# A change to a kernel

A Trainium2 kernel in raw Bass. Each change is traced through the code before it is run; then its result is given, and at the end why.

## The inputs

From the reference program:

~~~python
D_MODEL = 2048
BATCH = 1
SEQ = 256
DEPTH = 2
CHUNK = 64
N_A_LAYERS = DEPTH // 2
N_B_LAYERS = DEPTH - N_A_LAYERS
MEM_LEN = 256
MEM_HEADS = 4
MEM_WIDTH = D_MODEL // 4
MEM_HEAD_DIM = MEM_WIDTH // MEM_HEADS
MAIN_WIDTH = D_MODEL - MEM_WIDTH
SSM_HEAD_DIM = 64
SSM_HEADS = MAIN_WIDTH // SSM_HEAD_DIM
SSM_GROUPS = 4
SSM_STATE = 128
CONV_WIDTH = 4
SSM_CONV_DIM = MAIN_WIDTH + 2 * SSM_GROUPS * SSM_STATE
IN_A_WIDTH = MAIN_WIDTH + SSM_CONV_DIM + SSM_HEADS + MEM_WIDTH
DT_MIN = 1e-3
DT_MAX = 1e-1
ATTN_HEAD_DIM = 64
ATTN_HEADS = MAIN_WIDTH // ATTN_HEAD_DIM
KV_HEADS = 4
WINDOW = 128
WINDOW_CHUNKS = WINDOW // CHUNK
ROPE_THETA = 10000.0
IN_B_WIDTH = MAIN_WIDTH + MEM_WIDTH
KV_WIDTH = 2 * KV_HEADS * ATTN_HEAD_DIM
PEER_HEADS = 8
PEER_KEYS = 128
PEER_EXPERTS = PEER_KEYS * PEER_KEYS
PEER_QUERY_DIM = 128
PEER_TOPK = 16
PEER_BLOCK = 128
DEEPNORM_ALPHA = (2.0 * DEPTH) ** 0.25
DEEPNORM_BETA = (8.0 * DEPTH) ** -0.25
LN_EPS = 1e-5
RMS_EPS = 1e-5
~~~

The reference program's inputs, by name, type and shape:

~~~text
x: float32 [1, 256, 2048]
mem: float32 [1, 256, 2048]
positions: int32 [1, 256]
w_in_a: float32 [1, 2048, 4632]
conv_w: float32 [1, 4, 2560]
conv_b: float32 [1, 2560]
dt_bias: float32 [1, 24]
a_log: float32 [1, 24]
d_skip: float32 [1, 24]
ssm_norm_g: float32 [1, 1536]
w_kv_shared: float32 [2048, 512]
w_in_b: float32 [1, 2048, 2048]
attn_sinks: float32 [1, 24]
w_mem_kv: float32 [2, 2048, 1024]
w_out: float32 [2, 2048, 2048]
ln_g: float32 [2, 2, 2048]
ln_b: float32 [2, 2, 2048]
peer_wq: float32 [2, 2048, 1024]
peer_subkeys: float32 [2, 8, 2, 128, 64]
peer_u: float32 [2, 16384, 2048]
peer_v: float32 [2, 16384, 2048]
~~~

## The kernel

This version passes the check below. Parts that the changes do not touch are left out, as marked.

~~~python
import itertools
import concourse.bass as bass
from concourse import mybir
F32 = mybir.dt.float32
F32R = mybir.dt.float32r
U32 = mybir.dt.uint32
I32 = mybir.dt.int32
BF16 = mybir.dt.bfloat16
ALU = mybir.AluOpType
ACT = mybir.ActivationFunctionType
AX = mybir.AxisListType
P = 128
TOK = 256
NT = TOK // P
D = 2048
KC = D // P
# ... lines 17 to 24 left out
MAIN = 1536
MC = MAIN // P
GROUPS = 4
GC = MC // GROUPS
SSM_HEADS = 24
# ... lines 30 to 33 left out
PEER_H = 8
KEYS = 128
TOPK = 16
# ... lines 37 to 43 left out
S_MEM, S_INA, S_OUT, S_WQ, S_EXP, S_INB = 16, 36, KC, PEER_H, KEYS, 20
P_MEM = 0
P_INA = P_MEM + 2 * S_MEM
P_OUT0 = P_INA + 2 * S_INA
# ... lines 48 to 50 left out
P_INB = P_V0 + 2 * S_EXP
P_OUT1 = P_INB + 2 * S_INB
# ... lines 53 to 66 left out
C_DSKIP = C_CONVB + XBC_C
C_NORMG = C_DSKIP + MC
C_LN = C_NORMG + MC
C_FREQ = C_LN + 4 * 2 * KC
C_COLS = C_FREQ + 1
R_EPS = C_COLS
PAR = R_EPS + 2
# ... lines 74 to 93 left out
KEPT = HEAD_TRIPS * BODY
# ... lines 95 to 105 left out
LATE, SEEN = TOK - 64, TOK - 64 + P
LATE_SINK, EARLY_SINK = 0, SEEN + 1
LATE_AT, EARLY_AT = 1, 1 + LATE
SLAB_TRIG, SLAB_VTR, SLAB_SIN, SLAB_ROPE, SLAB_KDUP = 2, 4, 4, 5, 7
# ... lines 110 to 115 stand in the diff
Q_MEM, Q_SWA = 4, 8
def rope_chunk(n):
    return n if n < 2 else n - 2 + Q_SWA
def ropes_at(k):
    return (0, 1) if k == SLAB_ROPE else (k - 1 - Q_SWA + 2,) if Q_SWA < k <= S_INB else ()
class Chain:
    def __init__(self, eng, sem, settled=None):
        self.settled = settled
        self.eng, self.sem, self.n = eng, sem, 0
    def value(self):
        return self.n
    def mark(self, ins):
        ins.then_inc(self.sem, 1)
        self.n += 1
    def sync(self):
        self.eng.wait_ge(self.sem, self.value())
# ... lines 132 to 134 left out
    def settle_link(self, ins):
        self.mark(ins)
        self.settle()
    def link(self, ins):
        self.mark(ins)
        self.sync()
def build(nc, dram):
    ctxs = []
    def sem(name):
        c = nc.semaphore(name)
        ctxs.append(c)
        return c.__enter__()
    at = [(nc.sbuf_base + 31) // 32 * 32]
    def sb(name, shape, dt, offset=None):
# ... lines 149 to 151 left out
        if offset is None:
            offset = at[0]
            at[0] += (size + 31) // 32 * 32
        return nc.alloc_sbuf_tensor_at(name, shape, dt, offset=offset)
    arena_at = at[0]
# ... lines 157 to 166 left out
    act_l, act_h = act[:, :, 0:TOK], act[:, :, TOK:2 * TOK]
    ffn_dup, ffn_l, ffn_h = act[:, :, 0:NS], act[:, :, NS:NS + ND], act[:, :, NS + ND:NS + 2 * ND]
    hot_at = act_at - (BODY - HOUT) * ND * 4
    at[0] = max(at[0], hot_at + 2 * 2 * 4 * P * 4)
# ... lines 171 to 173 left out
    iota = sb("iota", [P, P], F32)[:, :]
    par = sb("par", [P, PAR], F32)
# ... lines 176 to 178 left out
    ident = ident_r.bitcast(F32)
    assert at[0] <= nc.sbuf_usable_end, at[0]
    epsc = par[:, R_EPS:R_EPS + 1]
    def A(off, *shape, dt=F32):
        n = 1
        for k in shape:
            n *= k
        assert off + n <= ARENA
        v = arena[:, off:off + n]
        if dt is not F32:
            v = v.bitcast(dt)
        names = "abcd"[:len(shape)]
        if len(shape) == 1:
            return v
        return v.rearrange(f"p ({' '.join(names)}) -> p {' '.join(names)}",
                           **{c: k for c, k in zip(names[1:], shape[1:])})
    psc = nc.psum_tensor("ps", [P, 8, 512], F32)
    ctxs.append(psc)
    ps = psc.__enter__()
    proj = A(0, S_INA, PITCH)
    xc = A(9360, XBC_C, TOK)
    cat = A(14480, KC, TOK)
# ... lines 201 to 203 left out
    xdt = A(21648, NT, SSM_HEADS, 64)
    cbm = A(24720, GROUPS, 384)
    ex = A(2560, 4, 384)
    mt = A(27024, 4, 384)
# ... lines 208 to 214 stand in the diff
    adt_r = nc.alloc_sbuf_tensor_at("adt_r", [P, 2, 48], F32R, offset=arena_at + 4 * 26512)
    dtw_f = nc.alloc_sbuf_tensor_at("dtw_r", [P, (KC + 2) * 2 * SSM_HEADS], F32R, offset=arena_at + 4 * 9360)
    dtw_r = dtw_f[:, :].rearrange("p (c w h) -> p c w h", w=2, h=SSM_HEADS)
# ... lines 218 to 224 left out
    vn1 = A(22672, NT, TOK)
# ... lines 226 to 233 left out
    xn = A(0, NT, D)
    xt = A(4096, KC, TOK)
    lnst = A(20200, NT, 4, 6)
    lnmv = A(20300, NT, 8)
# ... lines 238 to 251 left out
    gsm_s = par[:, R_EPS + 1:R_EPS + 2]
# ... lines 253 to 260 left out
    gate_t = par[:, R_DTB:R_DTB + ND]
# ... lines 262 to 267 left out
    eps_set, ident_loaded = sem("eps_set"), sem("ident_loaded")
# ... lines 269 to 272 left out
        sem(n) for n in ("dt_ready", "dtx_ready", "dte_ready", "dtl_in", "dtl_ready"))
# ... lines 274 to 276 left out
    xst_ready, xdt_ready = sem("xst_ready"), sem("xdt_ready")
    row_ready, ex_ready, m_ready = (sem(n) for n in ("row_ready", "ex_ready", "m_ready"))
    dtwh_ready, dtw_ready = sem("dtwh_ready"), sem("dtw_ready")
    dtc_ready, dtc_evac = sem("dtc_ready"), sem("dtc_evac")
# ... lines 281 to 286 stand in the diff
    ident_ready = sem("ident_ready")
    bank_ready = sem("bank_ready")
    var_ready, std_ready, rstd_ready = sem("var_ready"), sem("std_ready"), sem("rstd_ready")
    xn0_ready, xn1_ready = sem("xn0_ready"), sem("xn1_ready")
# ... lines 291 to 294 left out
        sem(n) for n in ("gd_ready", "ge_ready", "sel_ready", "selt_ready", "selt_evac"))
    onehot_ready, hot_ready, g_ready, g_evac, g_mul = (
        sem(n) for n in ("onehot_ready", "hot_ready", "g_ready", "g_evac", "g_mul"))
# ... lines 298 to 314 left out
    ATT = [[(0, m) for m in range(2)], [(0, m) for m in range(2)] + [(1, c) for c in range(MC)]]
# ... lines 316 to 328 left out
    def _(sp):
# ... lines 330 to 349 left out
        sp.dma_start(ident_in, dram["ident"]).then_inc(ident_loaded, 16)
# ... lines 351 to 356 left out
        sp.dma_start(par[:, 0:R_END], dram["rows"].partition_broadcast(P)).then_inc(consts_in, 16)
        sp.dma_start(lcon[:, 0:2, :], dram["tri"]).then_inc(l0_in, 16)
# ... lines 359 to 406 left out
        queries(1, row_inb + S_INB + S_OUT, P_WQ1)
# ... lines 408 to 414 left out
    def _(act):
        own = Chain(act, act_own)
        def hi(p, j):
            if p >= RING:
                act.wait_ge(piece_used, p - (RING - 1))
            act.wait_ge(raw_full[p // 2 % RAW_SLABS], 16 * (p // 2 // RAW_SLABS + 1))
            if p == 1:
                act.wait_ge(half_in, 16)
            nc.scalar.activation(wh[:, j, :], raw_piece(p), ACT.Copy).then_inc(hi_ready, 1)
        def t_stage(p0, t0, n, evac, done=0, beside=None, last=None, between=None, through=False):
            def close(k, bank, *pieces):
                take_side(p0, k, bank)
                for q, j in pieces[:1]:
                    hi(q, j)
                if between is not None:
                    between(k)
                if last is not None and k == n - 1:
# ... lines 432 to 434 left out
                for q, j in pieces[1:]:
                    hi(q, j)
            for j in range(done, RING):
                hi(p0 + j, j)
            for k in range(n):
                if last is not None and k == n - 1:
                    last(0)
                q = 2 * k + RING
                close(k, k % 2, *((p0 + q + e, (q + e) % RING) for e in range(2) if through or k < n - 2))
                if beside is not None:
                    beside(k)
        def take_side(p0, k, bank, n=TOK):
            act.wait_ge(piece_used, k * 2 + (p0 + 2))
            nc.scalar.activation(cross[:, 0:n], ps[:, bank, n:2 * n], ACT.Copy).then_inc(cross_out, 1)
        def copy_out(dst):
# ... lines 450 to 460 stand in the diff
            nc.scalar.activation(xh[:, q * CQ:(q + 1) * CQ, :], in_raw[:, q * CQ:(q + 1) * CQ, :],
                                 ACT.Copy).then_inc(xh_ready, 1)
        def exps(layer, k):
# ... lines 464 to 466 left out
            for u in range(4):
                keys = with_sink(s, u) if ATT[layer][k][0] else ssb[:, s, u, :]
                last = nc.scalar.activation(keys, keys, ACT.Exp,
                                            bias=asm[:, s, 1, u:u + 1], accum_out=asm[:, s, 2, u:u + 1])
# ... lines 471 to 474 left out
        def pt_copy(layer, k):
# ... lines 476 to 480 left out
            nc.scalar.activation(pt[:, g % 2, :, 0:n], ps[:, 4:6, 0:n], ACT.Copy).then_inc(pt_evac, 1)
        def o_copy(layer, k, bank):
# ... lines 483 to 485 left out
            if swa:
                nc.scalar.activation(cat[:, c, :], ps[:, bank, 0:TOK], ACT.Copy,
                                     scale=1.0 / ALPHA).then_inc(o_evac, 1)
            else:
                nc.scalar.activation(cat[:, MC + 2 * c:MC + 2 * c + 2, :],
                                     ps[:, bank, :].rearrange("p (a b) -> p a b", a=2),
                                     ACT.Copy, scale=1.0 / ALPHA).then_inc(o_evac, 1)
        def norm(n, p_end, p_next):
            if n < 3:
                hi(p_next, 0)
            for q in range(QX) if n % 2 else ():
                act.wait_ge(bank_ready, NORM_BANKS * n + 2 * q + 1)
                nc.scalar.activation(y_tile[NS:P, q * 512:(q + 1) * 512], ps[0:NS, q, :], ACT.Copy).then_inc(up_moved, 1)
            if n < 3:
                hi(p_next + 1, 1)
            act.wait_ge(var_ready, n + 1)
            nc.scalar.activation(lnmv[:, :, 2:3], lnmv[:, :, 1:2], ACT.Sqrt, bias=epsc,
                                 scale=ALPHA * ALPHA).then_inc(std_ready, 1)
            act.wait_ge(rstd_ready, n + 1)
            for b, e in XN_PARTS:
                summed = (y_tile[:, b * 512:e * 512] if n % 2
                          else ps[:, b:e, :].rearrange("p a b -> p (a b)"))
                nc.scalar.activation(xn[:, 0, b * 512:e * 512], summed,
                                     ACT.Identity, bias=lnmv[:, 0, 4:5], scale=lnmv[:, 0, 3:4]).then_inc(xn0_ready, 1)
            if n < 3:
                hi(p_next + 2, 2)
            for q in range(QX):
                b = 2 * q
                act.wait_ge(xtr_ready, 8 * n + b + 1)
                for c in (2 * b, 2 * b + 1):
                    gain, shift = C_LN + 2 * n * KC + c, C_LN + (2 * n + 1) * KC + c
                    nc.scalar.activation(xt[:, c, :], ps[:, b, (c % 2) * TOK:(c % 2 + 1) * TOK], ACT.Identity,
                                         bias=par[:, shift:shift + 1], scale=par[:, gain:gain + 1])\
                        .then_inc(xta_ready, 1)
                if n < 3:
                    act.wait_ge(xta_ready, 8 * n + 2 * (q + 1))
                    act.wait_ge(xtd_ready, 8 * n + 2 * (q + 1))
                    nc.scalar.activation(xh[:, q * CQ:(q + 1) * CQ, :], xt[:, q * CQ:(q + 1) * CQ, :],
                                         ACT.Copy).then_inc(xh_ready, 1)
        def scores_out(layer, h):
            act.wait_ge(sc_ready, PEER_H * layer + h + 1)
            b = 2 + 2 * (h % 3)
            nc.scalar.activation(sc.rearrange("p (t h) w k -> p t h w k", t=NT)[:, :, h],
                                 ps[:, b:b + 2, 0:TOK].rearrange("p w (t k) -> p t w k", t=NT),
                                 ACT.Copy).then_inc(sc_evac, 1)
# ... lines 531 to 535 left out
        def experts(layer, u0, v0, t0):
# ... lines 537 to 546 left out
            def gates_out(q):
                act.wait_ge(g_ready, q + (layer * QUADS + 1))
                nc.scalar.activation(gate_of[:, :, 4 * q:4 * q + 4],
                                     ps[:, 2 + q % 4, :].rearrange("p (t i) -> p i t", t=4)[:, KEPT:, :],
                                     ACT.Copy).then_inc(g_evac, 1)
# ... lines 552 to 585 left out
            for b in range(4):
                act.wait_ge(xr_ready, 4 * layer + b + 1)
                nc.scalar.activation(xrep[:, b * 512:(b + 1) * 512], ps[:, 2 + b, :], ACT.Copy).then_inc(xr_evac, 1)
# ... lines 589 to 591 left out
            for w in range(2):
                act.wait_ge(selt_ready, layer * 3 + w + 1)
                nc.scalar.activation(sel_t[:, w, :], ps[:, 2 + w, NS:TOK], ACT.Copy).then_inc(selt_evac, 1)
            act.wait_ge(selt_ready, layer * 3 + 3)
            nc.scalar.activation(gate_t, ps[:, 6, NS:TOK], ACT.Copy).then_inc(selt_evac, 1)
# ... lines 597 to 602 left out
            def v_trip(i, kept):
                for s in range(2):
                    for e in range(2):
                        hi(i * RING + (v0 + 2 * s + e), 2 * s + e)
                    if kept:
                        source = h_kept[:, i * 2 + s, :]
                    else:
                        act.wait_ge(act_ready, i * 2 + (layer * (S_EXP - KEPT) - KEPT + s + 1))
                        source = act_t[:, s, :]
                    nc.scalar.activation(ffn_h[:, s, :], source, ACT.Copy).then_inc(acth_ready, 1)
                    nc.scalar.activation(ffn_dup[:, s, :], source[:, 0:NS], ACT.Copy).then_inc(dup_ready, 1)
# ... lines 614 to 621 left out
            nc.scalar.activation(low_t[0:NS, :], vacc[NS:P, :], ACT.Copy).then_inc(low_moved, 1)
# ... lines 623 to 637 left out
        nc.scalar.activation(dtw_r[:, 0:KC, 0, :], dtw[:, :, :], ACT.Copy).then_inc(dtwh_ready, 1)
        nc.scalar.activation(dtw_r[:, KC:KC + 2, 0, :], dtw[:, 0:2, :], ACT.Copy).then_inc(dtwh_ready, 1)
        nc.scalar.activation(dtw_r[:, KC:KC + 2, 1, :], dtw[:, 0:2, :], ACT.Copy).then_inc(dtwh_ready, 1)
        t_stage(P_MEM, T_MEM, S_MEM, copy_out(lambda k: kvt_all[:, k, :]), done=RING, last=next_input)
        for j in range(RING):
            hi(P_INA + j, j)
        for n in range(4):
            act.wait_ge(vtr_ready, n + 1)
            dst = vn[:, n, :] if n < 2 else vn_spill[:, n - 2, :]
            nc.scalar.activation(dst, ps[:, 2 + n, :], ACT.Copy).then_inc(vn_ready, 1)
        nc.scalar.activation(kvt[:, 0:4, :], kvt_all[:, 0:4, :], ACT.Copy).then_inc(vn_ready, 1)
        act.wait_ge(spill_done, 32)
        act.wait_ge(vn_ready, 5)
        def beside_ina(k):
            if k == A_EXP:
                act.wait_ge(dtx_ready, 1)
                own.mark(nc.scalar.activation(dts[:, 2, :], dts[:, 1, :], ACT.Exp, scale=-1.0))
                nc.scalar.activation(dts[:, 4, 0:24], par[:, R_ALOG:R_ALOG + 24], ACT.Exp).then_inc(dte_ready, 1)
                own.sync()
                nc.scalar.activation(dts[:, 3, :], dts[:, 2, :], ACT.Ln, bias=1.0).then_inc(dtl_ready, 1)
            if k == A_ADT + 1:
                act.wait_ge(adt_ready, 1)
                nc.scalar.activation(adt_r[:, 0, :], dts[:, 6, :], ACT.Copy).then_inc(adth_ready, 1)
            if k == XBC_C:
                act.wait_ge(conv_done, 1)
                nc.scalar.activation(xc[:, MC:XBC_C, :], xc[:, MC:XBC_C, :], ACT.Silu).then_inc(silu_done, 1)
            if k == XBC_C + 1:
                nc.scalar.activation(xc[:, 0:MC, :], xc[:, 0:MC, :], ACT.Silu).then_inc(silu_done, 1)
            if k == A_CB:
                for g in range(GROUPS):
                    act.wait_ge(cb_ready, g + 1)
                    nc.scalar.activation(cbm[:, g, P:2 * P], ps[:, 2 + g, P:2 * P], ACT.Copy).then_inc(cbo_ready, 1)
# ... lines 670 to 681 left out
                early = proj[:, A_Z:A_SILU, LPAD:LPAD + TOK]
                nc.scalar.activation(early, early, ACT.Silu).then_inc(silu_done, 1)
        def ina_out(k, bank):
            nc.scalar.activation(proj[:, k, LPAD:LPAD + TOK], ps[:, bank, 0:TOK],
# ... lines 686 to 691 stand in the diff
            if h >= 4:
                act.wait_ge(m_ready, h - 3)
            bias = (dts[:, 7, h:h + 1], dts[:, 8, h:h + 1], dts[:, 7, 24 + h:25 + h])
            for b in range(3):
                ins = nc.scalar.activation(ex[:, s, b * P:(b + 1) * P], ps[:, bank, b * P:(b + 1) * P], ACT.Exp,
                                           bias=bias[b])
                if b < 2:
# ... lines 699 to 716 stand in the diff
        norm(1, P_INB, P_INB)
        def beside_inb(k):
            if k == SLAB_SIN:
                act.wait_ge(trig_in, 1)
                nc.scalar.activation(cs[:, :, :], ang[:, 0:2, :], ACT.Sin).then_inc(cossin_ready, 1)
            if k == SLAB_VTR + 1:
                act.wait_ge(vtr1_ready, 1)
                nc.scalar.activation(vn1_mid[0:64, :], ps[0:64, 7, 0:TOK], ACT.Copy).then_inc(vn1_ready, 1)
                nc.scalar.activation(vn1[:, :, :], ps[:, 6, :].rearrange("p (a b) -> p a b", a=2), ACT.Copy)\
                    .then_inc(vn1_ready, 1)
            if k == SLAB_KDUP:
                for a in range(KV_HEADS // 2):
                    act.wait_ge(kdup_ready, 2 * a + 2)
                    nc.scalar.activation(kdup[:, 2 * a:2 * a + 2, :],
                                         ps[:, 4 + a, :].rearrange("p (a b) -> p a b", a=2),
                                         ACT.Copy).then_inc(kdup_evac, 1)
# ... lines 733 to 739 left out
        t_stage(P_INB, T_INB, S_INB, copy_out(lambda k: proj1[:, k, :]), done=AHEAD, beside=beside_inb)
# ... lines 741 to 750 left out
        n_stage(P_OUT1, S_OUT, lambda i, s: cat[:, i * 2 + s, :])
# ... lines 752 to 756 left out
    def _(pe):
        def mm(out, lhs, rhs, start, stop, **kw):
            return nc.tensor.matmul(out, lhs, rhs, start=start, stop=stop, **kw)
# ... lines 760 to 763 left out
        def slab_t(piece, slab, par_, s4, first=False, x_from=None, then=None, lone=False, t0=0, side_t0=None):
# ... lines 765 to 769 left out
            for e in range(2):
                j = (2 * s4 + e) % RING
                pe.wait_ge(lo_ready, piece + (e + 1))
                for k in range(KC // 2):
                    kc = e * (KC // 2) + k
                    if x_from is not None and kc % CQ == 0:
# ... lines 776 to 780 left out
                if e == 0 and not lone:
                    fold(slab - 1, 1 - par_, t0 if side_t0 is None else side_t0)
                if then is not None:
                    then(e)
        def t_stage(p0, t0, n, x_count, closed=True, second=None):
            lead = t0 == 0
            for s in range(2):
                if lead and s == 1:
                    pe.wait_ge(ident_ready, 1)
                slab_t(p0 + 2 * s, t0 + s, s, s, first=lead, x_from=QX * (x_count - 1) if s == 0 else None,
                       lone=s == 0, then=second if s else None)
            with pe.Fori(1, n // 2) as i:
                for s in range(2):
# ... lines 794 to 802 stand in the diff
                    a_h, a_l = (a[:, s, t * P:(t + 1) * P] for a in (act_h, act_l))
                    for q in range(2):
                        out = ps[:, 4 * t + 2 * e + q, :]
                        w_hi, w_lo = (w[:, j, q * 512:(q + 1) * 512] for w in (wh, wl))
                        mm(out, a_h, w_hi, False, False, skip_group_check=True)
                        mm(out, a_h, w_lo, False, False, skip_group_check=True)
                    for q in range(2):
                        last = mm(ps[:, 4 * t + 2 * e + q, :], a_l, wh[:, j, q * 512:(q + 1) * 512], False, False,
                                  skip_group_check=True)
                last.then_inc(piece_used, 1)
        def last_slabs_n(piece, chunk):
            def products(s, e, t, q):
                a_h, a_l = (a[:, s, t * P:(t + 1) * P] for a in (act_h, act_l))
# ... lines 816 to 820 left out
            banks = [(t, q) for t in range(NT) for q in range(2)]
            pe.wait_ge(actl_ready, chunk + 1)
            pe.wait_ge(lo_ready, piece + 1)
# ... lines 824 to 826 left out
            pe.wait_ge(actl_ready, chunk + 2)
            pe.wait_ge(lo_ready, piece + 3)
# ... lines 829 to 831 left out
            pe.wait_ge(lo_ready, piece + 4)
# ... lines 833 to 840 left out
        def inject(bank):
            t = bank // 4
            for k in range(4):
                out = ps[:, bank, k * P:(k + 1) * P]
# ... lines 845 to 854 stand in the diff
        def slab_v(piece, chunk, dup, s):
            pe.wait_ge(actl_ready, chunk + 1)
            pe.wait_ge(dup_ready, dup)
            both, a_h, a_l = act[:, s, 0:2 * NS], ffn_h[:, s, NS:ND], ffn_l[:, s, NS:ND]
            for e in range(2):
                j = 2 * s + e
                pe.wait_ge(lo_ready, piece + (e + 1))
# ... lines 862 to 870 left out
        def last_slabs_v(piece, chunk, dup):
# ... lines 872 to 882 left out
            pe.wait_ge(actl_ready, chunk + 1)
            pe.wait_ge(dup_ready, dup)
            pe.wait_ge(lo_ready, piece + 1)
# ... lines 886 to 889 left out
            pe.wait_ge(actl_ready, chunk + 2)
            pe.wait_ge(dup_ready, dup + 1)
            pe.wait_ge(lo_ready, piece + 3)
# ... lines 893 to 896 left out
            pe.wait_ge(lo_ready, piece + 4)
# ... lines 898 to 954 left out
        def outs(layer, k, bank, free):
# ... lines 956 to 960 left out
            if swa:
                kv = 2 * c // (ATT_HEADS // KV_HEADS)
                of = slice(kv * 64, kv * 64 + 64)
                p0, p1 = pt[:, g % 2, 0, :], pt[:, g % 2, 1, :]
# ... lines 965 to 990 left out
        def queries(layer, p0, t0, x_count):
            for k in range(S_WQ):
                def then(e, k=k):
                    if e and k:
                        scores(layer, k - 1, t0)
                slab_t(p0 + 2 * k, t0 + k, k % 2, k, x_from=QX * (x_count - 1) if k == 0 else None, then=then,
                       lone=k == 0)
        def experts(layer, u0, v0, t0):
# ... lines 999 to 1007 left out
            def trip(i, slabs, first=False, spreads=False):
                for s in range(slabs):
                    then = None
                    if first and s == 0:
                        def then(e):
                            if e:
                                scores(layer, PEER_H - 1, t0 - S_WQ)
                    if spreads:
                        def then(e, s=s):
                            if 2 * s + e in Q_PIECE:
                                spread((i - SPREAD0) * Q_TRIP + Q_PIECE.index(2 * s + e))
# ... lines 1019 to 1091 left out
        def beside_ina(k, e):
            if k == A_CS and e:
                pe.wait_ge(adt_ready, 1)
                mm(ps[:, 6, 0:48], tri, dts[:, 6, :], True, True)
                mm(ps[:, 6, 64:88], strict, dts[:, 6, 0:24], True, True).then_inc(cs_ready, 1)
# ... lines 1097 to 1102 left out
            if k == A_XST and e:
                pe.wait_ge(silu_done, 2)
                pe.wait_ge(cbm_ready, GROUPS)
# ... lines 1106 to 1130 left out
        for k in range(A_PLAIN, S_INA):
            def beside(e, k=k):
                beside_ina(k, e)
            slab_t(P_INA + 2 * k, T_INA + k, k % 2, k, then=beside)
# ... lines 1135 to 1138 left out
        def rows(h):
            if h >= 2:
                pe.wait_ge(ex_ready, h - 1)
            bank = ps[:, 6 + h % 2, :]
            for k in range(2):
                a0, a1 = (adt_r[:, k, t * 24 + h:t * 24 + h + 1].broadcast_to([P, P]) for t in range(NT))
                mm(bank[:, 0:P], a0, tri_r[:, 0, :], k == 0, False, skip_group_check=True)
# ... lines 1146 to 1153 stand in the diff
                rows(h0 + 2)
                rows(h1 + 2)
            if c == 0:
                pe.wait_ge(evac_done, T_INA + S_INA)
            pe.wait_ge(m_ready, h1 + 1)
            if c >= 2:
                pe.wait_ge(y_done, c - 1)
            y0, y1 = ps[0:64, c % 2, 0:TOK], ps[64:P, c % 2, 0:TOK]
            mm(y0, xdt[:, 0, h0, :], mt[:, h0 % 4, 0:TOK], True, False)
# ... lines 1163 to 1178 stand in the diff
        to_dims(1)
        def beside_inb(k):
            if k == SLAB_VTR:
                pe.wait_ge(evac_done, T_INB + 4)
                for t in range(NT):
                    for c in range(2):
                        nc.tensor.transpose(ps[:, 6, t * TOK + c * P:t * TOK + (c + 1) * P],
                                            proj1[:, 2 + c, t * P:(t + 1) * P], ident)
                for c in range(2):
                    last = nc.tensor.transpose(ps[0:64, 7, c * P:(c + 1) * P], proj1[:, 2 + c, 64:P], ident)
# ... lines 1189 to 1212 left out
        for k in range(S_INB):
            g = k - SLAB_GROUP
            def then(e, k=k, g=g):
                if e == 0 and g == 1:
                    pe.wait_ge(kdup_evac, KV_HEADS // 2)
                    pe.wait_ge(vn1_ready, 2)
                if e == 0 and g >= 1:
                    turns(1, g - 1)
                if e == 0 and g >= 0:
                    group_scores(g, 2)
                if e == 1:
                    if g >= 1:
                        outs(1, g - 1, 6, n0 + g - 1)
                    beside_inb(k)
            slab_t(P_INB + 2 * k, T_INB + k, k % 2, k, x_from=3 * QX if k == 0 else None, then=then, lone=k == 0)
# ... lines 1228 to 1237 left out
        inject(2)
        inject(3)
# ... lines 1240 to 1242 left out
        inject(0)
        inject(1)
        turns(1, g + 1)
        outs(1, g + 1, 7, n0 + g)
        inject(4)
        inject(5)
        pe.wait_ge(o_evac, n0 + g + 1)
# ... lines 1250 to 1256 stand in the diff
        to_dims(3)
    @block.gpsimd
    def _(pool):
# ... lines 1260 to 1280 left out
    def _(dve):
        own = Chain(dve, dve_own, dve_settled)
        v = nc.vector
        def lo(p, j):
            dve.wait_ge(hi_ready, p + 1)
            v.tensor_tensor(wl[:, j, :], raw_piece(p), wh[:, j, :].bitcast(F32), ALU.subtract).then_inc(lo_ready, 1)
        def ahead(p0):
            for n in range(AHEAD):
                lo(p0 + n, n)
        def split_t(p0, n, done=0):
            for p in range(p0 + done, p0 + 2 * n):
                lo(p, p % RING)
# ... lines 1293 to 1295 left out
        def low_quarter(src, n, q):
            part = slice(q * CQ, (q + 1) * CQ)
            dve.wait_ge(xh_ready, QX * n + q + 1)
            v.tensor_tensor(xl[:, part, :], src[:, part, :], xh[:, part, :].bitcast(F32), ALU.subtract)\
                .then_inc(x_ready, 1)
# ... lines 1301 to 1308 stand in the diff
                    act_low(source(i, s), i * 2 + (c0 + s), act_l[:, s, :], act_h[:, s, :])
        def top(layer, k, bank):
            swa, c = ATT[layer][k]
            g = ATT0[layer] + k
# ... lines 1313 to 1315 left out
            if swa:
                sink = par[:, R_SINK + 2 * c:R_SINK + 2 * c + 2].unsqueeze(2).broadcast_to([P, 2, 2])
# ... lines 1318 to 1321 left out
            if swa:
                mask = rcon[:, 3 * P:].unsqueeze(1).broadcast_to([P, 2, SEEN])
                own.link(v.scalar_tensor_tensor(out=flat[:, :, LATE_AT:EARLY_SINK], in0=ps[:, bank:bank + 2, 0:SEEN],
                                                scalar=64 ** -0.5, in1=mask, op0=ALU.mult, op1=ALU.add))
                of = mx.rearrange("p (a b) -> p b a", a=2)
                own.mark(v.tensor_reduce(of[:, 1, :], flat[:, :, LATE_SINK:EARLY_AT], AX.X, ALU.max))
                own.link(v.tensor_reduce(of[:, 0, :], flat[:, :, EARLY_AT:EARLY_SINK + 1], AX.X, ALU.max))
            else:
                own.link(v.tensor_scalar(flat, ps[:, bank:bank + 2, :], MEM_D ** -0.5, None, ALU.mult))
                own.link(v.tensor_reduce(mx, ssb[:, s, :, :], AX.X, ALU.max))
            v.tensor_scalar(negm, mx, -1.0, None, ALU.mult).then_inc(negm_ready, 1)
        def normalise(layer, k):
# ... lines 1334 to 1338 left out
            own.link(v.reciprocal(den, den))
            if ATT[layer][k][0]:
                of, flat = den.rearrange("p (a b) -> p a b", a=2), both_heads(s)
                late, early = flat[:, :, LATE_AT:EARLY_AT], flat[:, :, EARLY_AT:EARLY_SINK]
                v.tensor_tensor(late, late, of[:, :, 1:2].broadcast_to([P, 2, LATE]), ALU.mult).then_inc(pn_ready, 1)
                v.tensor_tensor(early, early, of[:, :, 0:1].broadcast_to([P, 2, P]), ALU.mult).then_inc(pn_ready, 1)
                return
            v.tensor_tensor(ssb[:, s, :, :], ssb[:, s, :, :], den.unsqueeze(2).broadcast_to([P, 4, TOK]),
                            ALU.mult).then_inc(pn_ready, 1)
        def att_own(layer, g):
            n = 1
            for l, groups in enumerate(ATT):
                n += 2 * SSM_HEADS * l
# ... lines 1352 to 1355 left out
        def norm(n, p_end, p_next):
# ... lines 1357 to 1388 left out
            for q in range(QX):
                b = 2 * q + 1
                dve.wait_ge(xtr_ready, 8 * n + b + 1)
                for c in (2 * b, 2 * b + 1):
                    gain, shift = C_LN + 2 * n * KC + c, C_LN + (2 * n + 1) * KC + c
                    v.tensor_scalar(xt[:, c, :], ps[:, b, (c % 2) * TOK:(c % 2 + 1) * TOK], par[:, gain:gain + 1],
                                    par[:, shift:shift + 1], ALU.mult, ALU.add).then_inc(xtd_ready, 1)
# ... lines 1396 to 1402 left out
        def experts(layer, w0, v0, c0):
# ... lines 1404 to 1422 left out
            def unit(i):
# ... lines 1424 to 1426 left out
                done = slice((i - 1) * TOPK, i * TOPK)
# ... lines 1428 to 1499 left out
            v.tensor_copy(gsm[:, 0, 0:1], iota[:, 0:1]).then_inc(gd_ready, 1)
# ... lines 1501 to 1539 left out
            v.tensor_copy(gsm_s, iota[:, 0:1]).then_inc(hid_ready, 1)
# ... lines 1541 to 1549 left out
            done = 0
            for k in range(S_EXP):
                s = k % 2
                n = layer * (S_EXP - KEPT) + k - KEPT
                source = h_kept[:, k, :] if k < KEPT else act_t[:, s, :]
                if k >= KEPT:
                    dve.wait_ge(h_loaded[k % BODY], 16 * (n // BODY + 1))
                    dve.wait_ge(actl_ready, c0 + k - 1)
# ... lines 1558 to 1576 left out
                done = due
# ... lines 1578 to 1581 left out
        v.memset(epsc, EPS).then_inc(eps_set, 1)
# ... lines 1583 to 1592 left out
        split_t(P_MEM, S_MEM, done=RING)
# ... lines 1594 to 1627 left out
        def scale_xs(b):
            dve.wait_ge(xst_ready, b + 1)
            for t in range(NT):
                ins = v.tensor_tensor(
# ... lines 1632 to 1637 left out
                else:
                    own.sync()
                    ins.then_inc(xdt_ready, 1)
        for p in range(RING, 2 * S_INA):
# ... lines 1642 to 1649 left out
            if k == 1:
# ... lines 1651 to 1656 left out
                v.tensor_tensor(dts[:, 1, :], dts[:, 0, :], dts[:, 9, :], ALU.max).then_inc(dtx_ready, 1)
# ... lines 1658 to 1667 left out
            if k == A_ADT + 2:
                dve.wait_ge(adth_ready, 1)
                v.tensor_tensor(adt_r[:, 1, :], dts[:, 6, :], adt_r[:, 0, :].bitcast(F32), ALU.subtract).then_inc(adtr_ready, 1)
            if k == A_CS + 1:
                dve.wait_ge(cs_ready, 1)
                own.mark(v.tensor_scalar(dts[:, 7, :], ps[:, 6, 0:48], -1.0, None, ALU.mult))
                own.sync()
                v.tensor_copy(dts[:, 8, 0:24], ps[:, 6, 64:88]).then_inc(cs_evac, 1)
            if k == A_CB:
                for g in range(GROUPS):
                    dve.wait_ge(cbo_ready, g + 1)
                    v.tensor_tensor(cbm[:, g, :].rearrange("p (a b) -> p a b", a=3)[:, 0:3:2, :],
                                    ps[:, 2 + g, 0:384].rearrange("p (a b) -> p a b", a=3)[:, 0:3:2, :],
                                    lcon[:, 0, :].unsqueeze(1).broadcast_to([P, 2, P]), ALU.mult).then_inc(cbm_ready, 1)
# ... lines 1682 to 1692 left out
        dve.wait_ge(cbo_ready, GROUPS)
        dve.wait_ge(cbm_ready, GROUPS)
        dve.wait_ge(silu_done, 3)
        def gate_y(c):
            dve.wait_ge(y_ready, 2 * c + 2)
            own.link(v.scalar_tensor_tensor(out=cat[:, c, :], in0=xc[:, c, :],
                                            scalar=par[:, C_DSKIP + c:C_DSKIP + c + 1], in1=ps[:, c % 2, 0:TOK],
                                            op0=ALU.mult, op1=ALU.add))
            v.tensor_tensor(cat[:, c, :], cat[:, c, :], proj[:, A_Z + c, LPAD:LPAD + TOK],
                            ALU.mult).then_inc(y_done, 1)
        for h in range(SSM_HEADS):
            s, c = h % 4, h // 2
            dve.wait_ge(ex_ready, h + 1)
            dve.wait_ge(act_own, 1 + 3 * len(ATT[0]) + 2 * (h + 1))
            if h >= 4:
                dve.wait_ge(y_ready, h - 3)
# ... lines 1709 to 1727 stand in the diff
        both, turns, wide = ang[:, 0:2, :], ang[:, 4:6, :], ang[:, 6:8, :]
        angle = ang[:, 3, :].unsqueeze(1).broadcast_to([P, 2, TOK])
        def trig(part):
            if part == 0:
                dve.wait_ge(l1_in, 64)
                own.link(v.tensor_copy(ang[:, 2, :], posi))
                own.link(v.tensor_scalar(ang[:, 3, :], ang[:, 2, :], par[:, C_FREQ:C_FREQ + 1], None, ALU.mult))
                own.mark(v.tensor_scalar(ang[:, 4, :], ang[:, 3, :], 0.15915494309189535, 0.25, ALU.mult, ALU.add))
                own.link(v.tensor_scalar(ang[:, 5, :], ang[:, 3, :], 0.15915494309189535, 0.0, ALU.mult, ALU.add))
            if part == 1:
                own.link(v.tensor_scalar(wide, turns, 12582912.0, None, ALU.add))
                own.link(v.tensor_scalar(turns, wide, -12582912.0, None, ALU.add))
                own.link(v.scalar_tensor_tensor(out=wide, in0=turns, scalar=-6.28125, in1=angle,
                                                op0=ALU.mult, op1=ALU.add))
            if part == 2:
                own.link(v.scalar_tensor_tensor(out=wide, in0=turns, scalar=-0.0019350051879882812, in1=wide,
                                                op0=ALU.mult, op1=ALU.add))
                own.link(v.scalar_tensor_tensor(out=both, in0=turns, scalar=-3.019916050561733e-07, in1=wide,
                                                op0=ALU.mult, op1=ALU.add))
                own.mark(v.tensor_scalar(ang[:, 0, :], ang[:, 0, :], 1.5707963267948966, 3.1415925, ALU.add, ALU.min))
                own.link(v.tensor_scalar(ang[:, 1, :], ang[:, 1, :], 0.0, 3.1415925, ALU.add, ALU.min))
                v.tensor_scalar(both, both, -3.1415925, None, ALU.max).then_inc(trig_in, 1)
        def rope(n):
# ... lines 1751 to 1754 left out
            own.link(v.tensor_tensor(rtmp[:, n % 2, 0, :], proj1[:, c, :], cs[:, 0, :], ALU.mult))
            dve.wait_ge(rot_ready, n + 1)
            own.link(v.tensor_tensor(rtmp[:, n % 2, 1, :], ps[:, ROT_BANK[min(n, 2)], 0:TOK], cs[:, 1, :], ALU.mult))
            v.tensor_tensor(proj1[:, c, :], rtmp[:, n % 2, 0, :], rtmp[:, n % 2, 1, :], ALU.add).then_inc(rope_done, 1)
        for p in range(AHEAD, 2 * S_INB):
            lo(P_INB + p, p % RING)
# ... lines 1761 to 1794 left out
def shape_constants():
    import numpy as np
    k = np.arange(P)
    ident = np.eye(P)
    iota = np.broadcast_to(k, (P, P))
# ... lines 1800 to 1818 left out
def kernel(x, mem, positions, w_in_a, conv_w, conv_b, dt_bias, a_log, d_skip, ssm_norm_g, w_kv_shared, w_in_b,
# ... lines 1820 to 1840 left out
    ident, iota, rows_rep, tris, rcon, freq = shape_constants()
# ... lines 1842 to 1873 left out
~~~

## The check

Each version is built for the chip and then run in the instruction-level simulator with its race detector on. The run must end, and the outputs must be finite and agree with the reference within bounds. A version can fail by a data race, a semaphore race, a deadlock, NaN or inf, wrong values, a read of memory that it has not written, or a refusal by the build. The simulator fills memory that was never written with NaN and refuses most reads of bytes that still belong to an earlier tile.

## Change 1, to the kernel above

~~~diff
--- before.py
+++ after.py
@@ -110,6 +110,7 @@
 SLAB_GROUP = 8
 A_MEM, A_Z = XBC_C, XBC_C + MEM_HEADS
 A_PLAIN = 12
+YSQ_HEAD, SPLIT_HEAD = (9, 15, 21), (11, 17, 23)
 A_EXP, A_ADT, A_CS, A_CB, A_XST, A_GROUP, A_SILU = 4, 9, 12, 22, 24, 27, 30
 ROPES = 2 + MC
 ROT_BANK = (2, 3, 7)
@@ -208,7 +209,7 @@
     lcon = A(28560, 3, P)
     dtw = A(28944, KC, SSM_HEADS)
     dts = A(29328, 12, 48)
-    nrm = A(1536, 4, TOK)
+    nrm = A(1536, 2, GROUPS, NT)
     ident_in = A(29904, P)
     ysq = A(0, 2, GC, TOK)
     tri_r = nc.alloc_sbuf_tensor_at("tri_r", [P, 2, P], F32R, offset=arena_at + 4 * 26256)
@@ -281,6 +282,7 @@
     adth_ready, adtr_ready = sem("adth_ready"), sem("adtr_ready")
     y_ready, y_done = sem("y_ready"), sem("y_done")
     ysq_ready, ms_ready, rms_ready, cat_ready = (sem(n) for n in ("ysq_ready", "ms_ready", "rms_ready", "cat_ready"))
+    rinv_ready, rbc_ready = sem("rinv_ready"), sem("rbc_ready")
     s_ready, negm_ready, p_ready, pn_ready = (sem(n) for n in ("s_ready", "negm_ready", "p_ready", "pn_ready"))
     pt_ready, pt_evac, o_ready, o_evac = (sem(n) for n in ("pt_ready", "pt_evac", "o_ready", "o_evac"))
     acth_ready, actl_ready, act_ready = sem("acth_ready"), sem("actl_ready"), sem("act_ready")
@@ -450,11 +452,13 @@
             def evac(k, bank):
                 nc.scalar.activation(dst(k), ps[:, bank, 0:TOK], ACT.Copy).then_inc(evac_done, 1)
             return evac
-        def n_stage(p0, n, source):
-            for i in range(n // 2):
+        def n_stage(p0, n, source, done=0, source_ready=None):
+            for i in range(done, n // 2):
                 for s in range(2):
                     for e in range(2):
                         hi(i * RING + (p0 + 2 * s + e), 2 * s + e)
+                    if source_ready is not None and i == done and s == 0:
+                        act.wait_ge(*source_ready)
                     nc.scalar.activation(act_h[:, s, :], source(i, s), ACT.Copy).then_inc(acth_ready, 1)
         def high_quarter(n, q):
             act.wait_ge(memx_in[q], 16 * (n + 1))
@@ -686,6 +690,11 @@
                                  ACT.Copy if k < A_SILU else ACT.Silu).then_inc(evac_done, 1)
         t_stage(P_INA, T_INA, S_INA, ina_out, done=RING, beside=beside_ina)
         act.wait_ge(cs_evac, 1)
+        def squares(g):
+            act.wait_ge(y_done, GC * (g + 1))
+            if g >= 2:
+                act.wait_ge(ms_ready, g - 1)
+            nc.scalar.activation(ysq[:, g % 2, :, :], cat[:, g * GC:(g + 1) * GC, :], ACT.Square).then_inc(ysq_ready, 1)
         for h in range(SSM_HEADS):
             s, bank = h % 4, 6 + h % 2
             act.wait_ge(row_ready, h + 1)
@@ -699,18 +708,26 @@
                     own.mark(ins)
                 else:
                     ins.then_inc(ex_ready, 1)
-        for g in range(GROUPS):
-            act.wait_ge(y_done, MC)
-            if g >= 2:
-                act.wait_ge(ms_ready, g - 1)
-            nc.scalar.activation(ysq[:, g % 2, :, :], cat[:, g * GC:(g + 1) * GC, :], ACT.Square).then_inc(ysq_ready, 1)
-            act.wait_ge(ms_ready, g + 1)
-            if g == 0:
-                act.wait_ge(eps_set, 1)
-            nc.scalar.activation(nrm[:, g, :], ps[:, 2 + g % 2, 0:TOK], ACT.Sqrt, bias=epsc).then_inc(rms_ready, 1)
+            if h in YSQ_HEAD:
+                squares(YSQ_HEAD.index(h))
+            if h in SPLIT_HEAD:
+                j = SPLIT_HEAD.index(h)
+                hi(P_OUT0 + j, j)
+        first_high = lambda k: nc.scalar.activation(act_h[:, k, :], cat[:, k, :], ACT.Copy).then_inc(acth_ready, 1)
+        act.wait_ge(eps_set, 1)
+        act.wait_ge(ms_ready, GROUPS - 1)
+        nc.scalar.activation(nrm[:, 0, 0:GROUPS - 1, :], ps[:, 3, 0:NT * (GROUPS - 1)].rearrange("p (g t) -> p g t", t=NT),
+                             ACT.Sqrt, bias=epsc).then_inc(rms_ready, 1)
+        squares(GROUPS - 1)
         act.wait_ge(cat_ready, 1)
+        first_high(0)
+        hi(P_OUT0 + 3, 3)
+        act.wait_ge(ms_ready, GROUPS)
+        nc.scalar.activation(nrm[:, 0, GROUPS - 1, :], ps[:, 7, 0:NT], ACT.Sqrt, bias=epsc).then_inc(rms_ready, 1)
+        act.wait_ge(cat_ready, 2)
+        first_high(1)
         act.wait_ge(o_evac, 2)
-        n_stage(P_OUT0, S_OUT, lambda i, s: cat[:, i * 2 + s, :])
+        n_stage(P_OUT0, S_OUT, lambda i, s: cat[:, i * 2 + s, :], done=1, source_ready=(cat_ready, MC))
         norm(0, P_WQ0, P_WQ0)
         queries(0, P_WQ0, T_WQ0)
         experts(0, P_U0, P_V0, T_U0)
@@ -794,9 +811,11 @@
                     slab_t(i * RING + (p0 + 2 * s), i * 2 + (t0 + s), s, s)
             if closed:
                 fold(t0 + n - 1, 1)
-        def slab_n(piece, chunk, s):
+        def slab_n(piece, chunk, s, then=None):
             pe.wait_ge(actl_ready, chunk + 1)
             for e in range(2):
+                if e and then is not None:
+                    then()
                 j = 2 * s + e
                 pe.wait_ge(lo_ready, piece + (e + 1))
                 for t in range(NT):
@@ -845,10 +864,11 @@
                 x_h, x_l = (x[:, bank % 4 * 4 + k, t * P:(t + 1) * P] for x in (xh, xl))
                 mm(out, x_h, ident_r, k == 0, False, skip_group_check=True)
                 mm(out, x_l, ident_r, False, False, skip_group_check=True)
-        def n_stage(k, p0, c0, n, injected=False):
-            for bank in () if injected else range(8):
-                inject(bank)
-            with pe.Fori(0, n // 2 - 1) as i:
+        def n_stage(k, p0, c0, n, then=None):
+            if then is not None:
+                slab_n(p0, c0, 0, then=then)
+                slab_n(p0 + 2, c0 + 1, 1)
+            with pe.Fori(0 if then is None else 1, n // 2 - 1) as i:
                 for s in range(2):
                     slab_n(i * RING + (p0 + 2 * s), i * 2 + (c0 + s), s)
             last_slabs_n(p0 + 2 * n - 4, c0 + n - 2)
@@ -1146,8 +1166,24 @@
                 mm(bank[:, P:3 * P], a1, tri_r[:, :, :], False, False, skip_group_check=True)
             mm(bank[:, 0:P], ident_b, later_b, False, False, skip_group_check=True)
             mm(bank[:, 2 * P:3 * P], ident_b, later_b, False, True, skip_group_check=True).then_inc(row_ready, 1)
+        def mean_squares(g):
+            pe.wait_ge(ysq_ready, g + 1)
+            bank, at = (3, NT * g) if g < GROUPS - 1 else (7, 0)
+            for t in range(NT):
+                for c in range(GC):
+                    last = mm(ps[:, bank, at + t:at + t + 1], ysq[:, g % 2, c, t * P:(t + 1) * P], lcon[:, 2, 0:1],
+                              c == 0, c == GC - 1)
+            last.then_inc(ms_ready, 1)
+        def spread_norm(g):
+            pe.wait_ge(rinv_ready, 1 + g // (GROUPS - 1))
+            for t in range(NT):
+                at = g % 2 * TOK + t * P
+                last = mm(ps[:, 2 + g // 2, at:at + P], nrm[:, 1, g, t:t + 1].broadcast_to([P, P]), ident, True, True)
+            last.then_inc(rbc_ready, 1)
         rows(0)
         rows(1)
+        inject(4)
+        inject(5)
         for c in range(MC):
             h0, h1 = 2 * c, 2 * c + 1
             if c + 1 < MC:
@@ -1163,16 +1199,25 @@
             mm(y1, xdt[:, 0, h1, :], mt[:, h1 % 4, 0:TOK], True, False)
             mm(y0[:, P:TOK], xdt[:, 1, h0, :], mt[:, h0 % 4, TOK:TOK + P], False, True).then_inc(y_ready, 1)
             mm(y1[:, P:TOK], xdt[:, 1, h1, :], mt[:, h1 % 4, TOK:TOK + P], False, True).then_inc(y_ready, 1)
-        for g in range(GROUPS):
-            pe.wait_ge(ysq_ready, g + 1)
-            if g >= 2:
-                pe.wait_ge(rms_ready, g - 1)
-            for c in range(GC):
-                last = mm(ps[:, 2 + g % 2, 0:TOK], lcon[:, 2, :], ysq[:, g % 2, c, :], c == 0, c == GC - 1)
-            last.then_inc(ms_ready, 1)
+            if 2 * c + 1 in YSQ_HEAD:
+                mean_squares(YSQ_HEAD.index(2 * c + 1))
+        pe.wait_ge(ex_ready, SSM_HEADS)
+        inject(6)
+        spread_norm(0)
+        spread_norm(1)
         pe.wait_ge(y_done, MC)
-        pe.wait_ge(rms_ready, GROUPS)
-        n_stage(0, P_OUT0, 0, S_OUT)
+        inject(0)
+        spread_norm(2)
+        inject(1)
+        mean_squares(GROUPS - 1)
+        def inject_rest():
+            pe.wait_ge(cat_ready, MC - GC)
+            spread_norm(GROUPS - 1)
+            inject(2)
+            inject(7)
+            pe.wait_ge(cat_ready, MC)
+            inject(3)
+        n_stage(0, P_OUT0, 0, S_OUT, then=inject_rest)
         to_dims(0)
         queries(0, P_WQ0, T_WQ0, 3)
         experts(0, P_U0, P_V0, T_U0)
@@ -1250,7 +1295,7 @@
         inject(6)
         pe.wait_ge(o_evac, 16)
         inject(7)
-        n_stage(2, P_OUT1, S_OUT + S_EXP, S_OUT, injected=True)
+        n_stage(2, P_OUT1, S_OUT + S_EXP, S_OUT)
         to_dims(2)
         queries(1, P_WQ1, T_WQ1, 5)
         experts(1, P_U1, P_V1, T_U1)
@@ -1301,8 +1346,8 @@
         def act_low(src, chunk, low_of, high_of):
             dve.wait_ge(acth_ready, chunk + 1)
             v.tensor_tensor(low_of, src, high_of.bitcast(F32), ALU.subtract).then_inc(actl_ready, 1)
-        def split_n(p0, c0, n, source):
-            for i in range(n // 2):
+        def split_n(p0, c0, n, source, done=0):
+            for i in range(done, n // 2):
                 for s in range(2):
                     for e in range(2):
                         lo(i * RING + (p0 + 2 * s + e), 2 * s + e)
@@ -1709,19 +1754,35 @@
             v.tensor_tensor(mt[:, s, :], ex[:, s, :], cbm[:, h // 6, :], ALU.mult).then_inc(m_ready, 1)
             if h % 2 and c >= 1:
                 gate_y(c - 1)
+            if h in SPLIT_HEAD:
+                j = SPLIT_HEAD.index(h)
+                if j < 2:
+                    lo(P_OUT0 + j, j)
         gate_y(MC - 1)
-        for g in range(GROUPS):
-            dve.wait_ge(rms_ready, g + 1)
-            own.link(v.reciprocal(nrm[:, g, :], nrm[:, g, :]))
+        def inverse(of, n):
+            dve.wait_ge(rms_ready, n)
+            v.reciprocal(nrm[:, 1, of, :], nrm[:, 0, of, :]).then_inc(rinv_ready, 1)
+        def scaled(g):
+            dve.wait_ge(rbc_ready, max(g + 1, 2))
             for c in range(g * GC, (g + 1) * GC):
-                ins = v.scalar_tensor_tensor(out=cat[:, c, :], in0=cat[:, c, :],
-                                             scalar=par[:, C_NORMG + c:C_NORMG + c + 1], in1=nrm[:, g, :],
-                                             op0=ALU.mult, op1=ALU.mult)
-                own.mark(ins)
-        own.sync()
-        v.tensor_copy(dts[:, 10, 0:1], iota[:, 0:1]).then_inc(cat_ready, 1)
+                v.scalar_tensor_tensor(out=cat[:, c, :], in0=cat[:, c, :], scalar=par[:, C_NORMG + c:C_NORMG + c + 1],
+                                       in1=ps[:, 2 + g // 2, g % 2 * TOK:(g % 2 + 1) * TOK],
+                                       op0=ALU.mult, op1=ALU.mult).then_inc(cat_ready, 1)
+        first_low = lambda k: act_low(cat[:, k, :], k, act_l[:, k, :], act_h[:, k, :])
+        dve.wait_ge(y_done, MC)
+        inverse(slice(0, GROUPS - 1), 1)
+        scaled(0)
+        lo(P_OUT0 + 2, 2)
+        first_low(0)
+        scaled(1)
+        scaled(2)
+        inverse(slice(GROUPS - 1, GROUPS), 2)
+        lo(P_OUT0 + 3, 3)
+        first_low(1)
+        scaled(GROUPS - 1)
+        dve.wait_ge(cat_ready, MC)
         dve.wait_ge(o_evac, 2)
-        split_n(P_OUT0, 0, S_OUT, lambda i, s: cat[:, i * 2 + s, :])
+        split_n(P_OUT0, 0, S_OUT, lambda i, s: cat[:, i * 2 + s, :], done=1)
         norm(0, P_WQ0, P_WQ0)
         experts(0, P_WQ0, P_V0, S_OUT)
         norm(1, P_INB, P_INB)
~~~

### Trace

1. The diff in order.
- `YSQ_HEAD`, `SPLIT_HEAD` are new constants.
- `nrm` shrinks from 1024 to 16 words at arena word 1536.
- `rinv_ready` and `rbc_ready` are new.
- ACT `n_stage` gains `done` and `source_ready`. Three of the four `squares(g)` calls and three `hi` calls move into the head loop. Two Sqrt reads (bank 3 columns 0:6, bank 7 columns 0:2) replace four.
- PE `slab_n` and `n_stage` gain `then`, and the automatic injection disappears. `mean_squares` and `spread_norm` are new, and injections are spread out. The layer-1 call loses `injected=True`.
- DVE `split_n` gains `done`. Two `lo` calls move into the head loop. `inverse`, `scaled` and `first_low` replace the old block and its `own` marks.

2. Arithmetic. `mean_squares` uses ysq `[128, 128 tokens]` as stationary and `lcon[:, 2, 0:1]` as moving, so output partition m holds token m's sum. Does one column of lcon suffice? The old product with all of `lcon[:, 2, :]` had to give the mean on every partition, so its columns are equal. `spread_norm` has stationary `nrm[k]` repeated 128 times and moving `ident`: out[m, n] = nrm[n]. That is token n's inverse on every partition, as `scaled` needs. Both operands are F32. Columns are g*2+t, matching the `(g t)` view. The math holds.

3. Head loop, squares. At h=9 ACT waits `y_done` 3. `gate_y(2)` runs in DVE's h=7 turn and needs `y_ready` 6, from PE c=2. ACT's h=9 exp needs `row_ready` 10, issued at c=3. PE waits `ysq_ready` 1 at the end of c=4. No cycle. h=15 needs `y_done` 6 (`gate_y(5)`, h=13). h=21 needs 9 (`gate_y(8)`, h=19) and `ms_ready` 1, from c=4. The fourth needs 12 and `ms_ready` 2. Slots g%2 are therefore freed before reuse.

4. Does ysq, words 0 to 1535, land early on live data? These are proj slabs 0 to 5, convolution inputs. ACT waited on `conv_done` before Silu, and ex at word 2560 already overwrites later slabs. nrm occupies 1536 to 1551, clear of both.

5. Early weights. `hi(P_OUT0+j, j)` waits `piece_used` for P_OUT0-3, -2, -1 and, for j=3, P_OUT0. The INA stage supplies P_OUT0 in all. `lo` for j=0 and 1 follows at h=11 and 17; `lo` for j=2 and 3 follows the loop. ACT order is 0, 1, 2, 3, so `hi_ready` p+1 identifies each piece. The SP load order is left out; on the printed lines only freed raw slots are needed. `act_own` is still marked twice per head, so DVE's constant holds.

6. Injections 4 and 5 follow `rows(1)`. Are those banks being read? The cbm reads were covered by `cbm_ready` GROUPS at A_XST. The pt copy of banks 4:6 precedes the use of pt in outs. The other layer-0 attention banks and lines 1135-1138 are left out, so their last waits cannot be inspected. Afterwards rows use 6 and 7, y uses 0 and 1, means use 3 and 7, and `spread_norm` uses 2 and 3, so 4 and 5 stay untouched.

7. Bank 3. Means of groups 0 to 2 fill columns 0:6. The Trainium skill's PSUM page says a starting matmul clears bits over the bank but keeps data, so closed groups stay readable. ACT waits `ms_ready` 3, reads, and raises `rms_ready` 1. DVE raises `rinv_ready` 1, and only then does `spread_norm(2)` write bank 3. `spread_norm(0)` and `(1)` fill bank 2. `scaled(0)` waits max(1, 2)=2, so PE has left bank 2 before DVE reads it. That closes a collision which waiting for 1 would have left open.

8. Banks 6, 7, 0, 1. PE waits `ex_ready` 24 before `inject(6)` and before group 3's means in bank 7. It waits `y_done` 12 before injecting 0 and 1. ACT reads bank 7 after `ms_ready` 4.

9. Tail. `slab_n` with e=0 writes banks 4t+q = 0, 1, 4, 5, all injected. Before e=1, `inject_rest` waits `cat_ready` 9, meaning groups 0 to 2 are scaled and banks 2 and 3 idle. `spread_norm(3)` waits `rinv_ready` 1+3//3=2, which lies after ACT's bank 7 read. Injections 2 and 7 are then safe. `scaled(3)` gets `rbc_ready` 4 and raises `cat_ready` to 12, and `inject(3)` follows. e=1 writes 2, 3, 6, 7, all injected; bank 6 earlier. Each bank is injected exactly once.

10. Could the tail wait in a circle? DVE: `scaled(0)`, `lo` 2, `first_low(0)` (ACT after `cat_ready` 1), `scaled(1)`, `scaled(2)` (`rbc_ready` 3, after inject 0), `inverse` (`rms_ready` 2). ACT reaches that after `first_high(0)`, `hi` 3 and `ms_ready` 4; PE gives 4 before `slab_n`. PE's `actl_ready` 1 comes from `first_low(0)`. `scaled(3)` needs only PE's `then`, whose needs are already met. ACT's `hi(P_OUT0+5)` waits piece P_OUT0+2, reached after `cat_ready` 12, on which ACT has no further part. The order terminates.

11. Operand hazards. The in-place scaling of groups 0 to 2 follows squares through ysq, ms, rms and rinv; group 3 goes through `rms_ready` 2. `first_low(0)` reads cat[0] after `acth_ready` 1, whose producer waited for `cat_ready` 1, so the same-engine read is ordered. From i=1 ACT waits `cat_ready` 12 and DVE waits the same count. act_h slot 0 is rewritten after `piece_used` P_OUT0+2, past chunk 0. `scaled` has one PSUM input, legal on Vector.

12. Loop counts. With `then`, chunks 0 and 1 are explicit, Fori 1 to 6 covers chunks 2 to 13, and the last slabs cover 14 and 15. The ACT and DVE loops start at i=1 likewise. Layer 1 keeps its explicit injections and Fori from 0.

13. No fault follows from the printed lines. The riskiest access is the early `inject(4)`/`inject(5)`, closed for cbm by `cbm_ready` GROUPS. Next is the sharing of banks 3 and 7, closed by `rinv_ready` 1 and 2. The remaining doubt is the unprinted layer-0 attention banks and the SP order. The forecast is a pass.

Verdict before the run: it passes the check (chance of passing: 77 in 100).

### Result

The version passed the check. It also gave the right result on a Trainium2 chip.

## Why change 1 passed

A near version failed with a data race:

~~~text
PsumBankConflict: PSUM bank conflict (core 0): DVE READ(ps) and the earlier PE WRITE(ps) both use PSUM bank 2, partitions 0-31, and nothing orders them: the earlier instruction is PE instruction #2070 and engine DVE is only synchronized with PE instructions through #2068.
Prior Instruction I-10749 :  PE Matmult out=[dt.float32@ps_set+1408:[[4096, 128], [1, 128]]] in=[dt.float32@ident_r_64_set:[[128, 128], [1, 128]], dt.float32@arena_49_set+1547:[[30720, 128], [0, 128]]] start_tensor_calc=True stop_tensor_calc=True tile_size=(128, 128) tile_position=(0, 0)  update:S[rbc_ready]++1
[cut]
~~~

From that version to this one:

~~~diff
--- before.py
+++ after.py
@@ -724,5 +724,5 @@
         hi(P_OUT0 + 3, 3)
         act.wait_ge(ms_ready, GROUPS)
-        nc.scalar.activation(nrm[:, 0, GROUPS - 1, :], ps[:, 3, TOK:TOK + NT], ACT.Sqrt, bias=epsc).then_inc(rms_ready, 1)
+        nc.scalar.activation(nrm[:, 0, GROUPS - 1, :], ps[:, 7, 0:NT], ACT.Sqrt, bias=epsc).then_inc(rms_ready, 1)
         act.wait_ge(cat_ready, 2)
         first_high(1)
@@ -1169,8 +1169,8 @@
         def mean_squares(g):
             pe.wait_ge(ysq_ready, g + 1)
-            at = NT * g if g < GROUPS - 1 else TOK
+            bank, at = (3, NT * g) if g < GROUPS - 1 else (7, 0)
             for t in range(NT):
                 for c in range(GC):
-                    last = mm(ps[:, 3, at + t:at + t + 1], ysq[:, g % 2, c, t * P:(t + 1) * P], lcon[:, 2, 0:1],
+                    last = mm(ps[:, bank, at + t:at + t + 1], ysq[:, g % 2, c, t * P:(t + 1) * P], lcon[:, 2, 0:1],
                               c == 0, c == GC - 1)
             last.then_inc(ms_ready, 1)
@@ -1212,6 +1212,6 @@
         mean_squares(GROUPS - 1)
         def inject_rest():
+            pe.wait_ge(cat_ready, MC - GC)
             spread_norm(GROUPS - 1)
-            pe.wait_ge(cat_ready, 2 * GC)
             inject(2)
             inject(7)
@@ -1764,5 +1764,5 @@
             v.reciprocal(nrm[:, 1, of, :], nrm[:, 0, of, :]).then_inc(rinv_ready, 1)
         def scaled(g):
-            dve.wait_ge(rbc_ready, g + 1)
+            dve.wait_ge(rbc_ready, max(g + 1, 2))
             for c in range(g * GC, (g + 1) * GC):
                 v.scalar_tensor_tensor(out=cat[:, c, :], in0=cat[:, c, :], scalar=par[:, C_NORMG + c:C_NORMG + c + 1],
~~~

The easiest place to break is bank 2, which holds the spread inverses of groups 0 and 1. In `spread_norm`, group 0 uses columns 0 to 255 and group 1 columns 256 to 511. DVE's `scaled(0)` reads only group 0's half, but disjoint columns give no protection. The Trainium skill's PSUM page says that access is guarded by bank and quadrant, not by address.

The near version waited `g + 1`, which is 1 for group 0. The message's write starts at word 1408, that is bank 2 column 384, with the operand at arena word 1547, that is `nrm[:, 1, 1, 1]`. It is the second matmul of `spread_norm(1)`, PE #2070, while DVE was synchronized only through #2068, the end of `spread_norm(0)`. Now `max(g + 1, 2)` makes `scaled(0)` wait for both.

Bank 3 has the same shape. `pe.wait_ge(cat_ready, MC - GC)`, 9, stands before `spread_norm(GROUPS - 1)`, so `scaled(2)` has finished reading the bank. Group 3's sums moved to bank 7, so neither PE's write of them nor ACT's Sqrt read meets `scaled(2)`. The message shows only the bank 2 pair; a failure on bank 3 alone was not run.

The trace in hindsight. The forecast was right. Step 7 decided it: it saw that `scaled(0)` "waits max(1, 2)=2" and named the collision that "waiting for 1 would have left open", which is the pair in the message. Step 9 closed the same hazard on bank 3 with `cat_ready` 9, and step 8 followed the means in bank 7. Steps 5 and 6 left open the SP load order and the unprinted layer-0 attention banks before `inject(4)` and `inject(5)`; the simulator pass settles these for the checker, and the chip run gave the right result.

To carry over. When one engine fills a PSUM bank in parts that share a quadrant and another reads a finished part, check that the reader waits for the last write into that bank and quadrant before the read, and that the next write into that bank and quadrant waits for the last read, even where the columns are disjoint.
